# A change to a kernel

A Trainium2 kernel in raw Bass. Each change is traced through the code before it is run; then its result is given, and at the end why.

## The inputs

From the reference program:

~~~python
D_MODEL = 1024
BATCH = 1
SEQ = 512
DEPTH = 2
CHUNK = 64
EPS = 1e-6
HEAD_DIM = 64
ATTN_WIDTH = D_MODEL // 2
ATTN_HEADS = ATTN_WIDTH // HEAD_DIM
ROPE_DIM = HEAD_DIM // 4
ROPE_THETA = 500000.0
IDX_HEADS = 4
IDX_DIM = 64
IDX_SCALE = (IDX_DIM ** -0.5) * (IDX_HEADS ** -0.5)
TOPK_MAX = 256
QBLOCK = 64
CONV_WIDTH = D_MODEL // 2
CONV_GROUPS = 8
CONV_K = 3
N_BRANCH = 2
MLP_HIDDEN = 4 * D_MODEL
PROJ_SIZES = (ATTN_WIDTH, ATTN_WIDTH, ATTN_WIDTH, IDX_HEADS * IDX_DIM, IDX_DIM, IDX_HEADS,
              CONV_WIDTH, CONV_WIDTH, CONV_WIDTH, N_BRANCH * D_MODEL)
IN_COLS = sum(PROJ_SIZES)
DEPTH_2 = 1
ATTN_WIDTH_2 = D_MODEL // 2
ATTN_HEAD_DIM = 64
N_ATTN_HEADS = ATTN_WIDTH_2 // ATTN_HEAD_DIM
MLSTM_WIDTH = D_MODEL - ATTN_WIDTH_2
N_MLSTM_HEADS = 4
MLSTM_HEAD_DIM = MLSTM_WIDTH // N_MLSTM_HEADS
MLSTM_CHUNK = 64
CONV_WIDTH_2 = 4
DILATED_PATTERNS = ((128, 1), (512, 4), (2048, 16))
ATTN_BLOCK = 128
ATTN_SCALE = ATTN_HEAD_DIM ** -0.5
N_MOD = 6
def setup_inputs(seed=0):
    out = dict(first_inputs(seed))
    for name, value in second_inputs(seed + 1).items():
        if name != "x":
            out[name + "_2"] = value
    return out
def setup_inputs(seed=0):
    import zlib
    import numpy as np
    out = dict(_drawn_inputs(seed))
    spreads = {}
    factors = {'g_mix_2': 5.21,
     'b_conv_2': 64.0,
     'b_igate_2': 64.0,
     'q_norm_g_2': 8.0,
     'k_norm_g_2': 8.0,
     'mlstm_norm_g_2': 22.047,
     'g_ffn_2': 11.193}
    for name, (base, spread) in spreads.items():
        noise = np.random.default_rng([zlib.crc32(name.encode()), seed]).standard_normal(out[name].shape)
        drawn = base * np.exp(spread * noise) if base else spread * noise
        out[name] = __import__('jax').numpy.asarray(drawn.astype(out[name].dtype))
    for name, factor in factors.items():
        out[name] = (out[name] * factor).astype(out[name].dtype)
    return out
~~~

## The kernel

This version passes the check below. Parts that the changes do not touch are left out, as marked.

~~~python
import numpy as np
from contextlib import ExitStack
import concourse.bass as bass
from concourse import mybir
F32 = mybir.dt.float32
F32R = mybir.dt.float32r
ALU = mybir.AluOpType
ACT = mybir.ActivationFunctionType
AX_X = mybir.AxisListType.X
P = 128
S = 512
D = 1024
KT = D // P
LAYERS = 2
HEADS, HD = 8, 64
IDX_HEADS = 4
TOPK = min(256, S // 4)
ATT = HEADS * HD
AT = ATT // P
TT = S // P
MH = 4
CHUNKS = 4
D_FF = 2816
FF_TILES = [8, 8, 6]
EPS = 1e-6
NEG = -1.0e30
OUTSIDE = -2.0e38
TAKEN = -3.0e38
BLK = 2048
ROW, FIRST_FREE = 4 * S, 16512
B_IQ, B_IK, B_Q, B_K, B_V, B_CONV, B_G1, B_YCONV, B_G0, B_YATT, B_MIX, B_MLP = 0, 1, 2, 4, 6, 8, 14, 18, 20, 24, 26, 30
LAYER_BLOCKS = B_MLP + 8 * CHUNKS
C_QA, C_KA, C_VA, C_IF, C_QM, C_KM, C_VM, C_OG, C_OUT, C_FF = 0, 2, 4, 6, 7, 9, 11, 13, 15, 19
HEAD2_SLOTS = [t for t in range(2 * C_IF, 2 * C_OUT) if t != 2 * C_IF + 1]
F_ROW = 32
SECOND_BLOCKS = C_FF + sum(n + 4 for n in FF_TILES)
T_OUT = 2 * C_OUT
T_FF = T_OUT + 2 * KT
SECOND_BANKS = [t % 4 for t in range(T_OUT)] + [n % 2 for n in range(KT)] + [n % 4 for n in range(KT)]
SECOND_BANKS += [(t - T_FF) % 4 for t in range(T_FF, T_FF + 2 * (SECOND_BLOCKS - C_FF))]
BANK_USES = [SECOND_BANKS[:t].count(b) for t, b in enumerate(SECOND_BANKS)]
BLOCKS = LAYERS * LAYER_BLOCKS + SECOND_BLOCKS
def first_tile(j):
    return 2 * j + 2 * min(max(j - B_YCONV, 0), 2) + 2 * min(max(j - B_YATT, 0), 2)
LAYER_TILES = first_tile(LAYER_BLOCKS)
TRI = [0, 128, 384, 768, 1280]
TRT = [0, 512, 896, 1152, 1280]
ROPE_SLOT = [0, 1, 2, 4, 5, 6, 7, 8, 9, 10, 11]
ROPE_GROUPS = ((0, 3), (3, 7), (7, 11))
ROPE_TURN = (5, 9, 13)
ROTARY = HD // 4
ROPES = len(ROPE_SLOT)
LOGIT_SLOT = 7
TOPK_SLOT = [s for s in range(11, 30) if s not in (18, 19, 25)]
# ... lines 55 to 63 stand in the diff
LP_GMLP, LP_CONV, LP_GNEXT, LP_INNER, LP_LAST, LP_N = 0, 8, 20, 28, 29, 30
SP_GMIX, SP_GFFN, SP_GFIN, SP_BCONV, SP_WCONV, SP_QG, SP_KG, SP_MG, SP_BADA, SP_BI, SP_BF, SP_G0, SP_N = (
    0, 8, 16, 24, 32, 64, 65, 66, 70, 118, 119, 120, 128)
def nth(layer, per_layer, k, step=1):
    return layer * (per_layer * step) + k * step + step
def two_blocks(nc, weights, ada, c_rows, consts, rope, tri_bias, mult_bias, tri_mask, layer_params, params, x_in, selectors, out):
    with ExitStack() as ctx:
        def sb(name, shape, dt=F32, scope=ctx):
            return scope.enter_context(nc.sbuf_tensor(name, shape, dt))
        sb("front", [P, (ROW - FIRST_FREE % ROW) // 4])
        x = sb("x", [P, KT, S])
        a_hi = sb("a_hi", [P, KT, S], F32R)
        a_lo = sb("a_lo", [P, KT, S], F32R)
        w_raw = sb("w_raw", [P, 2, BLK])
        w_hi = sb("w_hi", [P, 2, BLK], F32R)
        w_lo = sb("w_lo", [P, 2, BLK], F32R)
        v = sb("v", [P, TT, ATT])
        y_hi = sb("y_hi", [P, AT, S], F32R)
        y_lo = sb("y_lo", [P, AT, S], F32R)
        g = sb("g", [P, KT, S])
        cs_rope = sb("cs_rope", [P, 2, S])
        mrows = sb("mrows", [F_ROW + MH, 2, S])
        kc = sb("kc", [P, K_N])
        rms = sb("rms", [P, S])
        mt = sb("mt", [P, S])
        one = ExitStack()
        q = sb("q", [P, AT, S], F32, one)
        k = sb("k", [P, AT, S], F32, one)
        iqk = sb("iqk", [P, 3, S], F32, one)
        pr = sb("pr", [P, TRI[TT]], F32, one)
        pt = sb("pt", [P, TRT[TT]], F32, one)
        one.close()
        two = ExitStack()
        b_hi = sb("b_hi", [P, KT, S], F32R, two)
        b_lo = sb("b_lo", [P, KT, S], F32R, two)
        two.close()
        one.enter_context(nc.sbuf_tensor("region_1", [P, 2 * KT * S], F32))
        ctx.enter_context(one)
        yc_all = sb("yc", [P, KT * S + 2 * TT * MH])
        bias = sb("bias", [P, TRI[TT]])
        rms_col = sb("rms_col", [P, 3 * TT])
        lp = sb("lp", [P, LP_N])
        sp = sb("sp", [P, SP_N])
        mod = sb("mod", [P, 48])
        gs = sb("gs", [P, 2 * KT])
        ada_s = sb("ada_s", [P, 2])
        iw = sb("iw", [P, TT, IDX_HEADS])
        top = sb("top", [P, 3, 8])
        peak = sb("peak", [P, 2, 4 * TT])
        warm = sb("warm", [P, 1])
        nudge = sb("nudge", [P, 1])
        acol = sb("acol", [P, 2, TT, MH])
        qcol = sb("qcol", [P, 3, 32])
        mcol = sb("mcol", [P, 4, MH, TT])
        mgain = sb("mgain", [P, MH])
        next_gain = sb("next_gain", [P, KT])
        shift_parts = sb("shift_parts", [P, KT, 2], F32R)
        shift_sum = sb("shift_sum", [P, 2])
        ps = [ctx.enter_context(nc.psum_tensor(f"ps{b}", [P, S], F32)) for b in range(8)]
        def sem(name):
            return ctx.enter_context(nc.semaphore(name))
        params_loaded = sem("params_loaded")
        x_loaded = [sem(f"x_loaded{e}") for e in range(4)]
        setup_loaded = sem("setup_loaded")
        w0_loaded = [sem(f"w0_loaded{e}") for e in range(3)]
        first_hi = sem("first_hi")
        warm_set = sem("warm_set")
        x_first = sem("x_first")
        sq_added = sem("sq_added")
        w_loaded = [sem(f"w_loaded{s}") for s in range(2)]
        w_hi_ready = sem("w_hi_ready")
        v_halves = sem("v_halves")
        w_lo_ready = sem("w_lo_ready")
        tile_done = sem("tile_done")
        bank_free = [sem(f"bank_free{b}") for b in range(4)]
        lp_loaded = sem("lp_loaded")
        x_ready = sem("x_ready")
        x_hi = sem("x_hi")
# ... lines 142 to 155 left out
        rope_turned = sem("rope_turned")
# ... lines 157 to 159 left out
        logits_done = sem("logits_done")
        logits_used = sem("logits_used")
# ... lines 162 to 168 left out
        masked = sem("masked")
# ... lines 170 to 174 left out
        pair_copied = sem("pair_copied")
# ... lines 176 to 183 left out
        ada_loaded = sem("ada_loaded")
        ada_used = sem("ada_used")
        c_loaded = sem("c_loaded")
        c_silu = sem("c_silu")
        second_loaded = sem("second_loaded")
        xm_ready = sem("xm_ready")
        xm_hi = sem("xm_hi")
        xm_split = sem("xm_split")
        shift_hi = sem("shift_hi")
        shift_split = sem("shift_split")
        shift_done = sem("shift_done")
        plain_used = sem("plain_used")
        plain_scaled = sem("plain_scaled")
        shift_copied = sem("shift_copied")
        shift_turned = sem("shift_turned")
        gate_hi = sem("gate_hi")
        gate_split = sem("gate_split")
        gate_scaled = sem("gate_scaled")
        qn_sq = sem("qn_sq")
        qn_ss = sem("qn_ss")
        qn_ms = sem("qn_ms")
        qn_root = sem("qn_root")
        qn_spread = sem("qn_spread")
        qn_turned = sem("qn_turned")
        qk_normed = sem("qk_normed")
        v2_ready = sem("v2_ready")
        mc_first = sem("mc_first")
        mc_ready = sem("mc_ready")
        mc_tanh = sem("mc_tanh")
        mc_silu = sem("mc_silu")
        mv_ready = sem("mv_ready")
        og_ready = sem("og_ready")
        row_hi = sem("row_hi")
        row_split = sem("row_split")
        f_ready = sem("f_ready")
        f_log = sem("f_log")
        m_rows = sem("m_rows")
        m_exp = sem("m_exp")
        a_turned = sem("a_turned")
        a_cols = sem("a_cols")
        m_bc = sem("m_bc")
        m_scores = sem("m_scores")
        m_gap = sem("m_gap")
        m_decay = sem("m_decay")
        m_probs = sem("m_probs")
        m_num = sem("m_num")
        m_sq = sem("m_sq")
        m_ms = sem("m_ms")
        m_root = sem("m_root")
        m_spread = sem("m_spread")
        m_turned = sem("m_turned")
        m_out = sem("m_out")
        m_hi = sem("m_hi")
        m_split = sem("m_split")
        silu_done = sem("silu_done")
        x_final = sem("x_final")
        stored = sem("stored")
        block = ctx.enter_context(nc.Block())
        yc = yc_all[:, 0:KT * S].rearrange("p (k t) -> p k t", k=KT)
        def wcols(t, slot, deep, kt, c0, n):
            return t[:, slot, :].rearrange("p (k c) -> p k c", k=deep)[:, kt, c0:c0 + n]
        rot_m, ident, ones, half = (kc[:, c:c + P] for c in (K_ROT, K_ID, K_ONES, K_HALF))
        iq, ik = iqk[:, 0:2, :], iqk[:, 2:3, :]
        pr2 = iqk[:, :, :].rearrange("p a b -> p (a b)")[:, 0:TRI[TT]]
        probs, turned_probs = (pr, pr2), (pt, pr)
        acc = yc[:, KT - 1, :]
        shift_row = g[0:2, 2, 0:2 * P]
        nms, nroot, ntmp = g[:, 2, :], g[:, 3, :], g[:, 6, :]
        ada_w = v
        c_row, *ada_p = (yc[:, c:c + 2, :].rearrange("p a b -> p (a b)") for c in (0, 2, 4))
        mv_end = TT * MH * (P + 2)
        mv = yc_all[:, 0:mv_end].rearrange("p (t h c) -> p t h c", t=TT, h=MH)
        mq, mk = yc_all[:, mv_end:].rearrange("p (h t) -> p h t", h=MH), g[:, 0:4, :]
        og = [cs_rope[:, 0, :], mt[:, :], iq[:, 0, :], iq[:, 1, :]]
        tri = cs_rope[:, 1, 0:P]
        sel, iw_rows = mrows[:, 0, :], mrows[0:MH, 1, :]
        row_a, row_b, row_e, row_g = g[0:MH, 6, :], g[0:MH, 7, :], mrows[0:MH, 1, :], rms[0:MH, :]
        row_parts, sel_parts = (b_hi[0:F_ROW + MH, e, :] for e in range(2))
# ... lines 262 to 268 stand in the diff
        num_bank = [ps[b][:, 0:2 * (P + 2)].rearrange("p (t c) -> p t c", t=2) for b in (3, 2)]
        rope_tiles = [iq[:, 0, :], iq[:, 1, :], ik[:, 0, :], *(q[:, i, :] for i in range(AT)), *(k[:, i, :] for i in range(AT))]
        rope_group = [g[:, 4, :], g[:, 5, :], g[:, 6, :]]
        def rotary(r, e):
            group = [r < end for _, end in ROPE_GROUPS].index(True)
            at = ROTARY * (2 * (r - ROPE_GROUPS[group][0]) + e)
            return rope_tiles[r][HD * e:HD * e + ROTARY, :], rope_group[group][at:at + ROTARY, :]
        first_sq = [ps[b][:, :] for b in (3, 4, 5, 7)] * 2
        def f32(ap):
            return ap.bitcast(F32)
        @block.sync
        def _(sync):
            for e in range(4):
                piece = slice(e * BLK // 4, (e + 1) * BLK // 4)
                sync.dma_start(w_raw[:, 0, piece], weights[0][:, piece]
                               ).then_inc(w0_loaded[e] if e < 3 else w_loaded[0], 16)
                if e == 0:
                    for n in range(2):
                        sync.dma_start(x[:, n, :], x_in[n * P:(n + 1) * P]).then_inc((x_first, x_loaded[0])[n], 16)
                else:
                    sync.dma_start(x[:, 2 * e:2 * e + 2, :], x_in[2 * e * P:2 * (e + 1) * P].rearrange(
                        "(n p) t -> p n t", p=P)).then_inc(x_loaded[e], 16)
            sync.dma_start(w_raw[:, 1, :], weights[1]).then_inc(w_loaded[1], 16)
            for dst, src in ((kc[:, :], consts), (cs_rope[:, :, :], rope), (bias[:, 0:P], tri_bias)):
                sync.dma_start(dst, src).then_inc(setup_loaded, 16)
            with sync.Fori(1, BLOCKS // 2) as pair:
                for s in range(2):
                    sync.wait_ge(w_lo_ready, pair * 8 + 4 * (s - 1))
                    sync.dma_start(w_raw[:, s, :], weights[bass.ds(pair * 2 + s, 1)].rearrange("a p n -> p (a n)")
                                   ).then_inc(w_loaded[s], 16)
            sync.wait_ge(w_lo_ready, 4 * (BLOCKS - 2))
            sync.dma_start(w_raw[:, 0, :], weights[BLOCKS - 1]).then_inc(w_loaded[0], 16)
            for n in range(KT):
                sync.wait_ge(x_final, n + 1)
                sync.dma_start(out[n * P:(n + 1) * P, :], x[:, n, :]).then_inc(stored, 16)
            sync.wait_ge(stored, 16 * KT)
        @block.gpsimd
        def _(pool):
            def low_piece(s, e):
                piece = slice(e * BLK // 4, (e + 1) * BLK // 4)
                nc.gpsimd.tensor_tensor(w_lo[:, s, piece], w_raw[:, s, piece], f32(w_hi[:, s, piece]), ALU.subtract
                                        ).then_inc(w_lo_ready, 1)
            for s in range(2):
                for e in range(4):
                    pool.wait_ge(first_hi, 4 * s + e + 1)
                    low_piece(s, e)
            def split(n, s):
                pool.wait_ge(w_hi_ready, n - 1)
                for e in range(4):
                    low_piece(s, e)
            with pool.Fori(1, BLOCKS // 2) as pair:
                for s in range(2):
                    split(pair * 2 + s, s)
            split(BLOCKS - 1, (BLOCKS - 1) % 2)
        @block.tensor
        def _(pe):
            def low_parts(L, first):
                waited = set()
                def low(kt, deep=KT):
                    part = kt * 4 // deep
                    if part not in waited:
                        waited.add(part)
                        pe.wait_ge(w_lo_ready, nth(L, 4 * LAYER_BLOCKS, first + part))
                return low
            def product(o, s, deep, depth, c0, m, hi, lo, low, tiles=1, between=None, at=5):
                for kt in range(depth):
                    low(kt, deep)
                    if between is not None and kt == at:
                        between()
                    wh, wl = wcols(w_hi, s, deep, kt, c0, m), wcols(w_lo, s, deep, kt, c0, m)
                    nc.tensor.matmul(o, wh, hi(kt), start=kt == 0, stop=False)
                    nc.tensor.matmul(o, wh, lo(kt), start=False, stop=False)
                    last = nc.tensor.matmul(o, wl, hi(kt), start=False, stop=kt == depth - 1)
                last.then_inc(tile_done, tiles)
            def tile(L, t, s, deep, c0, hi, lo, low, m=P, depth=None, uses=None, tiles=1, between=None, at=5):
                pe.wait_ge(bank_free[t % 4], nth(L, LAYER_TILES // 4, t // 4 if uses is None else uses))
                product(ps[t % 4][0:m, :], s, deep, depth or deep, c0, m,
                        lambda kt: hi[:, kt, :], lambda kt: lo[:, kt, :], low, tiles, between, at)
            def tile_pair(o, s, src, ready, low, depth=KT, deep=None):
                for kt in range(depth):
                    ready(kt)
                    low(kt, deep or depth)
                    for u in range(len(o)):
                        wh, wl = (wcols(w, s, deep or depth, kt, u * P, P) for w in (w_hi, w_lo))
                        nc.tensor.matmul(o[u], wh, src[0][:, kt, :], start=kt == 0, stop=False)
                        nc.tensor.matmul(o[u], wh, src[1][:, kt, :], start=False, stop=False)
                        last = nc.tensor.matmul(o[u], wl, src[0][:, kt, :], start=False, stop=kt == depth - 1)
                        if kt == depth - 1:
                            last.then_inc(tile_done, 1)
            def high_first(o, s, hi_ready, lo_ready, count, low):
                for kt in range(KT):
                    low(kt)
                    pe.wait_ge(hi_ready, count(kt))
                    parts = [[wcols(w, s, KT, kt, u * P, P) for w in (w_hi, w_lo)] for u in range(2)]
                    for u in range(2):
                        nc.tensor.matmul(o[u], parts[u][0], a_hi[:, kt, :], start=kt == 0, stop=False)
                        nc.tensor.matmul(o[u], parts[u][1], a_hi[:, kt, :], start=False, stop=False)
                    pe.wait_ge(lo_ready, count(kt))
                    for u in range(2):
                        last = nc.tensor.matmul(o[u], parts[u][0], a_lo[:, kt, :], start=False, stop=kt == KT - 1)
                        if kt == KT - 1:
                            last.then_inc(tile_done, 1)
            def token_tiles(L, t, s, tokens, half, low, uses):
                for tt in tokens:
                    b = (t + tt) % 4
                    if half == 0:
                        pe.wait_ge(bank_free[b], nth(L, LAYER_TILES // 4, uses(t + tt)))
                    for kt in range(AT):
                        low(kt, AT)
                        n = half * AT + kt
                        ah, al = (m[:, n, tt * P:(tt + 1) * P] for m in (a_hi, a_lo))
                        wh, wl = (wcols(w, s, AT, kt, 0, 4 * P) for w in (w_hi, w_lo))
                        nc.tensor.matmul(ps[b][:, :], ah, wh, start=n == 0, stop=False)
                        nc.tensor.matmul(ps[b][:, :], ah, wl, start=False, stop=False)
                        last = nc.tensor.matmul(ps[b][:, :], al, wh, start=False, stop=n == KT - 1)
                    if half == 1:
                        last.then_inc(tile_done, 1)
                if half == 0 and tokens[-1] == TT - 1:
                    last.then_inc(v_halves, 1)
            def sum_squares(L, which):
                pe.wait_ge(sq_summed, nth(L, 2, which))
                for tt in range(TT):
                    last = nc.tensor.matmul(ps[6][:, tt:tt + 1], acc[:, tt * P:(tt + 1) * P], ones[:, 0:1],
                                            start=True, stop=True)
                last.then_inc(ss_done, 1)
            def turn_rms(L, which):
                pe.wait_ge(rms_spread, nth(L, 2, which))
                for tt in range(TT):
                    last = nc.tensor.transpose(ps[6][:, tt * P:(tt + 1) * P], g[:, 2, tt * P:(tt + 1) * P], ident)
# ... lines 398 to 404 stand in the diff
                                            k[rows, pair, 0:(i + 1) * P], start=True, stop=True)
                last.then_inc(scores_done, 1)
            def transposes(L, h):
                pe.wait_ge(probs_ready, nth(L, HEADS, h))
                if h % 2:
                    pe.wait_ge(pt_ready, nth(L, HEADS, h - 1))
                for j in range(TT):
                    for i in range(j, TT):
                        last = nc.tensor.transpose(key_bank[j][:, (i - j) * P:(i - j + 1) * P],
                                                   probs[h % 2][:, TRI[i] + j * P:TRI[i] + (j + 1) * P], ident)
                last.then_inc(probs_turned, 1)
            def values(L, pair):
                pe.wait_ge(pt_ready, nth(L, HEADS, 2 * pair + 1))
                if pair > 0:
                    pe.wait_ge(pair_copied, nth(L, AT, pair - 1))
                for j in range(TT):
                    for e in range(2):
                        h = 2 * pair + e
                        last = nc.tensor.matmul(ps[7][HD * e:HD * e + HD, j * P:], v[:, j, h * HD:(h + 1) * HD],
                                                turned_probs[e][:, TRT[j]:TRT[j + 1]], start=j == 0, stop=j == TT - 1)
                last.then_inc(pair_done, 1)
            def beside(L, s):
                for group, (r0, r1) in enumerate(ROPE_GROUPS):
                    if s == ROPE_TURN[group]:
                        n = 2 * ROTARY * (r1 - r0)
                        if group == 0:
                            pe.wait_ge(iw_ready, nth(L, 1, 0))
                            pe.wait_ge(rms_ready, nth(L, 2, 0))
# ... lines 433 to 438 stand in the diff
                    for i in range(TT):
                        last = nc.tensor.transpose(ps[6][:, IDX_HEADS * i:IDX_HEADS * (i + 1)],
                                                   iw_rows[:, i * P:(i + 1) * P], ident[0:IDX_HEADS, 0:IDX_HEADS])
                    last.then_inc(iw_turned, 1)
                if LOGIT_SLOT <= s < LOGIT_SLOT + IDX_HEADS:
                    pair, part = divmod(s - LOGIT_SLOT, 2)
                    if s == LOGIT_SLOT:
# ... lines 446 to 451 stand in the diff
                                                ik[rows, 0, 0:(i + 1) * P], start=True, stop=True)
                    last.then_inc(logits_done, 1)
                pair, part = divmod(s - HEAD_SLOT, 4)
                if part == 0 and 1 <= pair <= AT:
                    if pair == 1:
                        pe.wait_ge(v_ready, nth(L, 1, 0))
                    values(L, pair - 1)
                if 0 <= pair < AT:
                    if part == 0 and pair == 0:
                        pe.wait_ge(roped[1], nth(L, 1, 0, 32 * AT))
                        pe.wait_ge(roped[2], nth(L, 1, 0, 32 * AT))
                        pe.wait_ge(logits_used, nth(L, IDX_HEADS, IDX_HEADS - 1))
                    if part < 2:
                        scores(L, pair, part)
                    else:
                        transposes(L, 2 * pair + part - 2)
            pe.wait_ge(warm_set, 1)
            for _ in range(WARM_UP):
                nc.tensor.matmul(ps[6][:, 0:2 * P], f32(b_hi[:, 0, 0:P]), f32(b_hi[:, 0, 0:2 * P]), start=True, stop=True)
            with pe.Fori(0, LAYERS) as L:
                for j in range(B_MLP):
                    s, t = j % 2, first_tile(j)
                    low = low_parts(L, 4 * j)
                    if j == B_IK:
                        tile(L, t, s, KT, 0, a_hi, a_lo, low, m=HD + IDX_HEADS, tiles=2,
                             between=lambda: sum_squares(L, 0), at=7)
                        beside(L, t)
                        beside(L, t + 1)
                    elif B_V <= j < B_CONV:
                        for u in range(2):
                            token_tiles(L, first_tile(B_V), s, (2 * u, 2 * u + 1), j - B_V, low, lambda n: n // 4)
                            beside(L, t + u)
                    elif B_YCONV <= j < B_G0 or B_YATT <= j < B_MIX:
                        if j == B_YATT:
                            for u in range(4):
                                pe.wait_ge(bank_free[(t + u) % 4], nth(L, LAYER_TILES // 4, (t + u) // 4))
                            tile_pair([ps[(t + u) % 4][:, :] for u in range(4)], s, (y_hi, y_lo),
                                      lambda kt: pe.wait_ge(y_split, nth(L, AT, kt)), low, depth=AT)
                            continue
                        if j == B_YCONV:
                            pe.wait_ge(cy_split, nth(L, AT, AT - 1))
                        for u in range(4):
                            tile(L, t + u, s, AT, u * P, y_hi, y_lo, low)
                            if u % 2 and j < B_G0:
                                beside(L, 2 * j + u // 2)
                    else:
                        src = (b_hi, b_lo) if j >= B_MIX else (a_hi, a_lo)
                        if j == B_IQ:
                            for u in range(2):
                                pe.wait_ge(bank_free[u], nth(L, LAYER_TILES // 4, 0))
                            high_first((ps[0][:, :], ps[1][:, :]), s, x_hi, x_split, lambda kt: nth(L, 2 * KT, kt), low)
                            beside(L, 0)
                            beside(L, 1)
                            continue
                        if j == B_MIX:
                            for u in range(2):
                                pe.wait_ge(bank_free[(t + u) % 4], nth(L, LAYER_TILES // 4, (t + u) // 4))
                            tile_pair([ps[(t + u) % 4][:, :] for u in range(2)], s, src,
                                      lambda kt: pe.wait_ge(merged_split, nth(L, KT, kt)), low)
                            continue
                        for u in range(2):
                            turn = (lambda: turn_rms(L, 0)) if j == B_Q and u == 0 else None
                            tile(L, t + u, s, KT, u * P, *src, low, between=turn, at=4)
                            if j < B_YATT:
                                beside(L, 2 * j + u)
                def chunk(c, first, last):
                    for b in range(8):
                        low = low_parts(L, c * 32 + 4 * (B_MLP + b))
                        if first and b == 0:
                            for u in range(2):
                                pe.wait_ge(bank_free[u], nth(L, LAYER_TILES // 4, first_tile(B_MLP) // 4))
                            tile_pair((ps[0][:, :], ps[1][:, :]), 0, (a_hi, a_lo),
                                      lambda kt: pe.wait_ge(x_split, nth(L, 2 * KT, KT + kt)), low)
                            sum_squares(L, 1)
                            continue
                        if b == 4:
                            for u in range(2):
                                pe.wait_ge(bank_free[u], nth(L, LAYER_TILES // 4, c * 4 + (first_tile(B_MLP) + 8) // 4))
# ... lines 530 to 642 left out
            def a_turns():
                pe.wait_ge(pt_ready, nth(L, HEADS, HEADS - 1))
# ... lines 645 to 727 left out
                    pe.wait_ge(y_split, nth(L, AT, AT - 1))
                pe.wait_ge(bank_free[n % 2], nth(L, LAYER_TILES // 4, BANK_USES[t]))
                product(ps[n % 2][:, :], j % 2, AT, AT, n % 4 * P, P, lambda kt: y_hi[:, kt, :], lambda kt: y_lo[:, kt, :],
                        lows[j - C_OUT])
            pe.wait_ge(mc_silu, 2 * MH)
            pe.wait_ge(mv_ready, 1)
            pe.wait_ge(a_cols, 1)
            m_products(0)
            attended(0)
            attended(1)
            for h in range(MH):
                if h + 2 < MH:
                    m_maxima(h + 2)
                m_values(h)
                if h + 1 < MH:
                    m_products(h + 1)
                    attended(h + 2)
            m_turn(0)
            m_turn(1)
            for n in range(5, KT):
                attended(n)
            m_turn(2)
            m_turn(3)
            for n in range(4):
                pe.wait_ge(bank_free[n], nth(L, LAYER_TILES // 4, BANK_USES[T_OUT + KT + n]))
            tile_pair([ps[n][:, :] for n in range(4)], (C_OUT + 2) % 2, (a_hi, a_lo),
                      lambda kt: pe.wait_ge(m_split, kt + 1), lows[2], depth=AT)
            for n in range(4):
                t = T_OUT + KT + 4 + n
                pe.wait_ge(bank_free[n], nth(L, LAYER_TILES // 4, BANK_USES[t]))
                product(ps[n][:, :], (C_OUT + 3) % 2, AT, AT, n * P, P, lambda kt: a_hi[:, kt, :], lambda kt: a_lo[:, kt, :],
                        lows[3])
            j, hid = C_FF, 0
            for nt in FF_TILES:
                for b in range(nt):
                    t = T_FF + 2 * (j - C_FF)
                    low = low_parts(L, 4 * j)
                    if j == C_FF:
                        plain_gates(j % 2, low)
                        j += 1
                        continue
                    if j == C_FF + 1:
                        for u in range(2):
                            pe.wait_ge(bank_free[2 + u], nth(L, LAYER_TILES // 4, BANK_USES[t + u]))
                        tile_pair((ps[2][:, :], ps[3][:, :]), j % 2, (a_hi, a_lo), normed_ready(1), low)
                        j += 1
                        continue
                    for u in range(2):
                        tile(L, SECOND_BANKS[t + u], j % 2, KT, u * P, a_hi, a_lo, low, uses=BANK_USES[t + u])
                    j += 1
                for b in range(4):
                    t = T_FF + 2 * (j - C_FF)
                    low = low_parts(L, 4 * j)
                    if b == 0:
                        for u in range(2):
                            pe.wait_ge(bank_free[SECOND_BANKS[t + u]], nth(L, LAYER_TILES // 4, BANK_USES[t + u]))
                        tile_pair([ps[SECOND_BANKS[t + u]][:, :] for u in range(2)], j % 2, (b_hi, b_lo),
                                  lambda kt: pe.wait_ge(h_split, nth(L, 8 * CHUNKS, hid + kt)), low, depth=nt, deep=KT)
                        j += 1
                        continue
                    for u in range(2):
                        tile(L, SECOND_BANKS[t + u], j % 2, KT, u * P, b_hi, b_lo, low, depth=nt, uses=BANK_USES[t + u])
                    j += 1
                hid += nt
        @block.scalar
        def _(act):
            def w_split(L, n, at=0):
                act.wait_ge(w_loaded[n % 2], nth(L, LAYER_BLOCKS // 2, at * 4 + n // 2, 16))
                nc.scalar.activation(w_hi[:, n % 2, :], w_raw[:, n % 2, :], ACT.Copy).then_inc(w_hi_ready, 1)
            def x_parts(n, gain, square_first=False):
                if square_first:
                    nc.scalar.activation(g[:, n % 2, :], x[:, n, :], ACT.Square).then_inc(x_sq, 1)
                nc.scalar.activation(a_hi[:, n, :], x[:, n, :], ACT.Copy, scale=gain).then_inc(x_hi, 1)
                if not square_first:
                    nc.scalar.activation(g[:, n % 2, :], x[:, n, :], ACT.Square).then_inc(x_sq, 1)
            def root(L, which):
                nc.scalar.activation(warm[:, :], ones[:, 0:1], ACT.Sqrt)
                act.wait_ge(ms_ready, nth(L, 2, which))
# ... lines 806 to 816 stand in the diff
            def turned(L, h):
                act.wait_ge(probs_turned, nth(L, HEADS, h))
                to = turned_probs[h % 2]
                nc.scalar.activation(to[:, TRT[0]:TRT[1]], ps[4][:, :], ACT.Copy)
                nc.scalar.activation(to[:, TRT[1]:TRT[2]], ps[5][:, 0:384], ACT.Copy)
                nc.scalar.activation(to[:, TRT[3]:TRT[4]], ps[5][:, 384:512], ACT.Copy)
                nc.scalar.activation(to[:, TRT[2]:TRT[3]], ps[6][:, 0:256], ACT.Copy)
                act.drain().then_inc(pt_ready, 1)
            def pair_out(L, pair):
                act.wait_ge(pair_done, nth(L, AT, pair))
                nc.scalar.activation(q[:, pair, :], ps[7][:, :], ACT.Copy).then_inc(pair_copied, 1)
            def y_high(L, i):
                act.wait_ge(pair_copied, nth(L, AT, i))
                nc.scalar.activation(y_hi[:, i, :], q[:, i, :], ACT.Copy).then_inc(y_hi_ready, 1)
            act.dma_start(sp[:, :], params).then_inc(params_loaded, 16)
            def first_piece(s, e):
                piece = slice(e * BLK // 4, (e + 1) * BLK // 4)
                nc.scalar.activation(w_hi[:, s, piece], w_raw[:, s, piece], ACT.Copy).then_inc(first_hi, 1)
            def first_square(n):
                if n > 3:
                    act.wait_ge(sq_added, n - 3)
                nc.scalar.activation(first_sq[n], x[:, n, :], ACT.Square).then_inc(x_sq, 1)
            for e in range(4):
                act.wait_ge(w0_loaded[e] if e < 3 else w_loaded[0], 16)
                first_piece(0, e)
                if e == 0:
                    act.wait_ge(params_loaded, 16)
                    act.wait_ge(x_first, 16)
                for n in (2 * e, 2 * e + 1):
                    if n != 0:
                        act.wait_ge(x_loaded[e], 16)
                    nc.scalar.activation(a_hi[:, n, :], x[:, n, :], ACT.Copy, scale=sp[:, SP_G0 + n:SP_G0 + n + 1]
                                         ).then_inc(x_hi, 1)
                if e > 0:
                    first_square(e - 1)
            act.wait_ge(w_loaded[1], 16)
            for e in range(4):
                first_piece(1, e)
                first_square(3 + e)
            first_square(KT - 1)
            act.wait_ge(setup_loaded, 16 * 3)
            def beside(L, s, t):
                b = t % 4
                if s < 2:
                    nc.scalar.activation(iq[:, s, :], ps[b][:, :], ACT.Copy).then_inc(bank_free[b], 1)
                    act.drain()
                for r in (0, 1) if s == 1 else [r for r, slot in enumerate(ROPE_SLOT) if slot + 1 == s > 2]:
                    group = [r < end for _, end in ROPE_GROUPS].index(True)
                    if r > 1:
                        act.wait_ge(qk_ready, nth(L, ROPES - 2, r - 2))
                    for e in range(2):
                        in_tile, in_group = rotary(r, e)
                        act.dma_start(in_group, in_tile).then_inc(rope_gathered[group], 16)
                for group, (r0, r1) in enumerate(ROPE_GROUPS):
                    if s == ROPE_SLOT[r1 - 1] + 3:
                        act.wait_ge(rope_turned, nth(L, len(ROPE_GROUPS), group))
                        for r in range(r0, r1):
                            for e in range(2):
                                in_tile, in_group = rotary(r, e)
                                act.dma_start(in_tile, in_group).then_inc(roped[group], 16)
                if s == 1:
                    act.wait_ge(x_split, nth(L, 2 * KT, KT - 1))
                    act.dma_start(lp[:, :], layer_params[bass.ds(L, 1)].rearrange("a p n -> p (a n)")
                                  ).then_inc(lp_loaded, 16)
                if 2 * B_CONV <= s < 2 * B_G1 and (s - 2 * B_CONV) % 6 >= 4:
                    i = 2 * ((s - 2 * B_CONV) // 6) + s % 2
                    act.wait_ge(cy_ready, nth(L, AT, i))
                    nc.scalar.activation(y_hi[:, i, :], g[:, 6 + s % 2, :], ACT.Copy).then_inc(cy_hi, 1)
                pair, part = divmod(s - HEAD_SLOT, 4)
                if part == 0 and 1 <= pair <= AT:
                    pair_out(L, pair - 1)
                if 0 <= pair < AT:
                    if part < 2:
                        exps(L, pair, part)
                    else:
                        turned(L, 2 * pair + part - 2)
                if s in Y_SLOT:
                    y_high(L, Y_SLOT.index(s))
# ... lines 895 to 1159 left out
        def _(dve):
# ... lines 1161 to 1242 left out
            def mask_scores(L, pair, part, scale):
                dve.wait_ge(scores_done, nth(L, HEADS, 2 * pair + part))
                nc.vector.memset(nudge[:, :], 0.0)
                for i, e in MASK_ORDER[part]:
                    nc.vector.tensor_tensor_reduce(out=probs[e][:, TRI[i]:TRI[i + 1]], in0=score_bank(i, e),
                                                   in1=bias[:, TRI[i]:TRI[i + 1]], scale=-scale, scalar=3.0e38,
                                                   op0=ALU.add, op1=ALU.min, accum_out=peak[:, e, i:i + 1]
                                                   ).then_inc(masked, 1)
            def normalise(L, h):
                e = h % 2
                dve.wait_ge(exps_done, nth(L, HEADS, h))
# ... lines 1254 to 1290 left out
            def beside(L, s, t):
                if s == 0:
                    norm(L, 0)
                if s == 5:
                    dve.wait_ge(iw_turned, nth(L, 1, 0))
                    nc.vector.tensor_copy(iw[:, :, :].rearrange("p a b -> p (a b)"), ps[6][:, 0:TT * IDX_HEADS])
                for group, (r0, r1) in enumerate(ROPE_GROUPS):
                    if s == ROPE_SLOT[r1 - 1] + 3:
                        n = 2 * ROTARY * (r1 - r0)
                        plain, swapped = rope_group[group][0:n, :], g[0:n, 7, :]
                        dve.wait_ge(rot_done, nth(L, len(ROPE_GROUPS), group))
# ... lines 1302 to 1304 left out
                        tt(plain, plain, swapped, ALU.add).then_inc(rope_turned, 1)
                if s == 2:
# ... lines 1307 to 1309 left out
                    iws = slice(HD, HD + IDX_HEADS)
                    nc.vector.scalar_tensor_tensor(iw_rows, ps[2][iws, :], (64 ** -0.5) * (IDX_HEADS ** -0.5),
# ... lines 1312 to 1319 left out
                if LOGIT_SLOT <= s < LOGIT_SLOT + IDX_HEADS:
                    pair, part = divmod(s - LOGIT_SLOT, 2)
                    dve.drain()
                    dve.wait_ge(logits_done, nth(L, IDX_HEADS, s - LOGIT_SLOT))
# ... lines 1324 to 1327 left out
                    last.then_inc(logits_used, 1)
# ... lines 1329 to 1333 left out
                    if s == LOGIT_SLOT + IDX_HEADS - 1:
# ... lines 1335 to 1337 left out
                if 2 * B_CONV <= s < 2 * B_G1:
                    if s == 2 * B_CONV:
                        dve.wait_ge(lp_loaded, nth(L, 1, 0, 16))
                        for group, (r0, r1) in enumerate(ROPE_GROUPS):
                            dve.wait_ge(roped[group], nth(L, 1, 0, 32 * (r1 - r0)))
# ... lines 1343 to 1794 left out
        for pair in range(2):
# ... lines 1796 to 1808 left out
    at = 0
# ... lines 1810 to 1823 left out
    def rows4(vec, at=0):
# ... lines 1825 to 1859 left out
~~~

## The check

Each version is built for the chip and then run in the instruction-level simulator with its race detector on. The run must end, and the outputs must be finite and agree with the reference within bounds. A version can fail by a data race, a semaphore race, a deadlock, NaN or inf, wrong values, a read of memory that it has not written, or a refusal by the build. The simulator fills memory that was never written with NaN and refuses most reads of bytes that still belong to an earlier tile.

## Change 1, to the kernel above

~~~diff
--- before.py
+++ after.py
@@ -55,9 +55,11 @@
 HEAD_SLOT = 31
 GATE_SLOT = [*range(2 * B_G1, 2 * B_YCONV), *range(2 * B_G0, 2 * B_YATT)]
 Y_SLOT = [40, 41, 43, 47]
-SCORE_ORDER = [[(3, 0), (3, 1), (1, 0)], [(1, 1), (2, 0), (2, 1), (0, 0), (0, 1)]]
+SCORE_ORDER = [[(3, 0), (3, 1)], [(1, 0), (1, 1), (2, 0), (2, 1), (0, 0), (0, 1)]]
 LOGIT_ORDER = [[(i, e) for i, e in part if i > 0] for part in SCORE_ORDER]
-MASK_ORDER = [[(3, 0), (3, 1), (1, 0)], [(2, 0), (0, 0), (1, 1), (2, 1), (0, 1)]]
+MASK_ORDER = [[(3, 0), (3, 1)], [(1, 0), (2, 0), (0, 0), (1, 1), (2, 1), (0, 1)]]
+FIRST_MASKS = len(MASK_ORDER[0])
+HEAD0_LAST = 2
 ADA_LOADED, ADA_SUMMED = (0, 5, 7, 10), (3, 6, 9, 12)
 K_ROT, K_ID, K_ONES, K_HALF, K_N = 0, 128, 256, 384, 512
 WARM_UP = 8
@@ -262,7 +264,7 @@
         key_bank = (ps[4][:, :], ps[5][:, 0:384], ps[6][:, 0:256], ps[5][:, 384:512])
         query_bank = (ps[5][:, 384:512], ps[6][:, 0:256], ps[5][:, 0:384], ps[4][:, :])
         def score_bank(i, e):
-            return {3: ps[4 + e][:, :], 2: ps[4 + e][:, 0:384], 1: ps[6][:, 256 * e:256 * e + 256],
+            return {3: ps[4 + e][:, :], 2: ps[4 + e][:, 0:384], 1: ps[6 + e][:, 0:256],
                     0: ps[4 + e][:, 384:512]}[i]
         gained_acc, gain_sq = yc[:, KT - 2, :], qcol[:, 2, 0:KT]
         m_bank, m_pr = (ps[3][:, :], ps[2][:, :], ps[7][:, :], ps[7][:, :]), (bias, pr)
@@ -398,7 +400,9 @@
                 last.then_inc(rms_turned, 1)
             def scores(L, pair, part):
                 if part == 1:
-                    pe.wait_ge(masked, nth(L, TT * HEADS, 2 * TT * pair + 2))
+                    pe.wait_ge(masked, nth(L, TT * HEADS, 2 * TT * pair + FIRST_MASKS - 1))
+                    if pair > 0:
+                        pe.wait_ge(pair_copied, nth(L, AT, pair - 1))
                 for i, e in SCORE_ORDER[part]:
                     rows = slice(HD * e, HD * e + HD)
                     last = nc.tensor.matmul(score_bank(i, e), q[rows, pair, i * P:(i + 1) * P],
@@ -433,6 +437,7 @@
                         pe.wait_ge(rope_gathered[group], nth(L, 1, 0, 32 * (r1 - r0)))
                         if group > 0:
                             pe.wait_ge(rope_turned, nth(L, len(ROPE_GROUPS), group - 1))
+                            pe.wait_ge(logits_used, nth(L, IDX_HEADS, 2 * group - 1))
                         nc.tensor.matmul(ps[7][0:n, :], rot_m[0:n, 0:n], rope_group[group][0:n, :], start=True, stop=True
                                          ).then_inc(rot_done, 1)
                 if s == ROPE_TURN[0]:
@@ -446,6 +451,8 @@
                         pe.wait_ge(roped[0], nth(L, 1, 0, 32 * 3))
                     else:
                         pe.wait_ge(logits_used, nth(L, IDX_HEADS, s - LOGIT_SLOT - 1))
+                    if pair == 1 and part == 1:
+                        pe.wait_ge(rope_turned, nth(L, len(ROPE_GROUPS), 1))
                     for i, e in LOGIT_ORDER[part]:
                         rows = slice(HD * e, HD * e + HD)
                         last = nc.tensor.matmul(score_bank(i, e), iq[rows, pair, i * P:(i + 1) * P],
@@ -806,11 +813,11 @@
                 nc.scalar.activation(rms_col[:, 8:12], rms_col[:, 4:8], ACT.Sqrt).then_inc(root_ready, 1)
             def exps(L, pair, part):
                 for n, (i, e) in enumerate(MASK_ORDER[part]):
-                    act.wait_ge(masked, nth(L, TT * HEADS, 2 * TT * pair + 3 * part + n))
+                    act.wait_ge(masked, nth(L, TT * HEADS, 2 * TT * pair + FIRST_MASKS * part + n))
                     row = probs[e][:, TRI[i]:TRI[i + 1]]
                     nc.scalar.activation(row, row, ACT.Exp, scale=-1.0, bias=peak[:, e, i:i + 1],
                                          accum_out=peak[:, e, 8 + i:9 + i])
-                    if part == 1 and n == 1:
+                    if part == 1 and n == HEAD0_LAST:
                         act.drain().then_inc(exps_done, 1)
                 if part == 1:
                     act.drain().then_inc(exps_done, 1)
~~~

### Trace

1. Hunks in order.
- Constants: (1,0) moves from part 0 to part 1 of `SCORE_ORDER` and `MASK_ORDER`; `LOGIT_ORDER` follows; `FIRST_MASKS` = 2; `HEAD0_LAST` = 2.
- `score_bank`: (1,1) moves from `ps[6][:, 256:512]` to `ps[7][:, 0:256]`; (1,0) stays in `ps[6][:, 0:256]`.
- `scores`: part 1 waits `masked` at offset `FIRST_MASKS - 1`, plus `pair_copied` when pair > 0.
- Rope matmul on ps7: groups 1 and 2 gain a `logits_used` wait.
- Logits: pair 1 part 1 gains a `rope_turned` wait.
- `exps`: `masked` offset `FIRST_MASKS * part + n`, and the head-0 signal at n == 2.

2. Operand shapes. Block (1,e) has 256 key columns, and TRI[2] - TRI[1] = 384 - 128 = 256, matching `ps[7][:, 0:256]`. It is 1 KiB of a 2 KiB bank. VectorE reads PSUM legally, and its other input is `bias` in SBUF, so each instruction has one PSUM tensor input. No SBUF grows. Both constants are defined at module level before use. This closes.

3. Do the mask counts still agree? Each pair has 2 + 6 = 8 masks, which is 2 * TT. For L=0, pair 0, PE part 1 waits `nth(0, 32, 1)` = 2, so (3,0) and (3,1) have been read. The following writes are (1,0) ps6, (1,1) ps7, (2,0) ps4, (2,1) ps5, (0,0) ps4 and (0,1) ps5. The two banks of part 0 are ps4 and ps5, both covered. Pair 3 waits 24 + 2 = 26, and in layer 1 pair 0 waits 34. ACT part 0 waits 1, 2; part 1 waits 3..8. These name exactly the mask just written, because `exps` enumerates the same `MASK_ORDER`. The counts close.

4. Is the early `exps_done` right? Head 0's part 1 entries are n = 0 (1,0), n = 1 (2,0), n = 2 (0,0); its row 3 was in part 0. The drain at n == 2 therefore follows all four head-0 rows. The end-of-part drain follows head 1. There are two increments per pair, matching `nth(L, HEADS, h)` in `normalise`.

5. Can part 0 of a later pair overwrite ps4 or ps5? In PE program order `values(L, pair - 1)` stands before `scores(L, pair, 0)` in the same slot and waits `pt_ready` for head 2(pair-1)+1. That increment is on an ACT drain after the copies from ps4, ps5 and ps6. The same wait covers ps6 for (1,0) in part 1.

For pair 0, the wait `logits_used` with index 3 shows DVE finished the last logits. This closes.

6. The new ps7 tenant against the attention value products. For pair 1: `values(0)` writes ps7, `pair_out` copies it and increments `pair_copied`. Part 1 of pair 1 waits `nth(L, 4, 0)` = 1, so the ACT read is complete before (1,1) lands. Pair 3 waits 3.

In the other direction, `values(pair)` writes ps7 after `pt_ready` of the pair's odd head, which follows `probs_turned`, `probs_ready`, `exps_done` and all eight `masked` counts. DVE has then read (1,1). Both directions close.

7. Can the new `pair_copied` wait hang? PE slot 35 issues `values(0)`, incrementing `pair_done`, then scores part 0. ACT slot 35 runs `pair_out(L, 0)` before `exps(L, 1, 0)` and waits only for `pair_done`. PE part 1 is slot 36. No dependence runs back from slot 36 to that copy, so no cycle appears.

8. The new ps7 tenant against rope. Group 0 turns at PE slot 5. Logits run at slots 7, 8, 9, 10.
- Slot 7, pair 0 part 0: (3,0), (3,1) in ps4 and ps5, after `roped[0]` reaches 96. Those DMAs were issued after ACT waited `rope_turned` for group 0, so DVE's read of ps7 is past.
- Slot 8, pair 0 part 1: (1,1) writes ps7, safe by the same order.
- Slot 9: group 1's matmul waits `logits_used` index 2*1-1 = 1, value 2. That is slot 8's consumption. The logits part 0 that follows avoids ps7.
- Slot 10: pair 1 part 1 waits `rope_turned` index 1, value 2, after group 1's result has been consumed.
- Slot 13: group 2 waits index 3, value 4, so slot 10's logits have been read.

In layer 1 every `nth` shifts by 4 or 3, with the same pairing. Races on ps7 close here.

9. Does slot 10 form a cycle? DVE's turn for group 1 is at `ROPE_SLOT[6] + 3` = 7 + 3 = 10. In `beside` that loop stands before the logits block. It needs `rot_done` from PE slot 9, which needs `logits_used` = 2 from DVE slot 8. PE then issues slot 10's logits and DVE consumes them after the turn. The chain is PE 9, DVE turn, PE 10, DVE logits. Group 2's new wait at slot 13 needs DVE slot 10. No cycle.

10. Before pair 0's part 1, ps7 has no `pair_copied` wait. In a layer, PE has waited `roped[2]` at 128 in slot 31; the group 2 DMAs follow `rope_turned` index 2, so ps7 is free. The first-layer squares in ps7 are long before, with the norm between. This closes for the two layers.

11. The second block reuses these helpers at `HEAD2_SLOTS`, and its driver lines and earlier ps7 users are left out. Printed pieces: `m_bank` gives ps7 to mLSTM heads 2 and 3, whose `m_maxima(h + 2)` stands after `attended(0)`, and `attended` waits on `y_split` for the last pair. That is after all scores. Whether some earlier hidden user of ps7 is ordered before pair 0 part 1 cannot be read; it stays a residual doubt, not a finding.

12. Do transposes overwrite unread head-1 scores? Head 0's `transposes` writes ps5 and ps6 after `probs_ready`. If the hidden tail of `normalise` signals it from DVE, the (1,1), (2,1) and (0,1) masks precede it in that FIFO queue. The (1,1) scores have left ps6 and `transposes` does not target ps7, so the new placement adds no overlap.

13. Two row tiles in one bank: e = 0 contracts partitions 0..63 and e = 1 partitions 64..127. The Trainium skill's PSUM page says different row tiles must not reach one bank together. Under the new map e = 0 uses ps4 and ps6, and e = 1 uses ps5 and ps7, so neighbours within a part never share a bank. `values` starts with j = 0 over the whole width, so leftover written bits from (1,1) are cleared for each half.

14. Hidden logits arithmetic, lines 1324 to 1327, presumably follows `LOGIT_ORDER`; for each i, e = 0 still precedes e = 1, so an accumulation seeded at e = 0 keeps its order. The actual lines are not shown.

15. Weighing: the riskiest new access is (1,1) in ps7. Within the layers it is closed by `pair_copied`, `logits_used`, `rope_turned` and `roped[2]`; the second block's earlier ps7 use is the only open place. No printed line shows a fault, so the forecast is a pass.

Verdict before the run: it passes the check (chance of passing: 84 in 100).

### Result

The version passed the check. It also gave the right result on a Trainium2 chip.

## Why change 1 passed

A near version failed with a data race:

~~~text
PsumBankConflict: PSUM bank conflict (core 0): PE WRITE(ps6) and the earlier PE WRITE(ps6) both use PSUM bank 6, partitions 0-31, and nothing orders them: the earlier instruction is PE instruction #192 and engine PE is only synchronized with PE instructions through #141. PSUM collision: two Tensor Engine matmuls from different row tiles (stationary operands at SBUF partitions 0 and 64, tiling mode 64x128) write the same PSUM bank quadrant (partitions 0-127 and 0-127) without ordering. The PE array runs different row tiles of one tiling mode concurrently; on trn2 this is NRT error 1004 (PSUM_COLLISION) at 4 or more fp32 columns per matmul and silently wrong sums at 1-2 columns.
[cut]
~~~

From that version to this one (the hunks that bear on the fault; one other is left out):

~~~diff
--- before.py
+++ after.py
@@ -56,8 +56,9 @@
 GATE_SLOT = [*range(2 * B_G1, 2 * B_YCONV), *range(2 * B_G0, 2 * B_YATT)]
 Y_SLOT = [40, 41, 43, 47]
-SCORE_ORDER = [[(3, 0), (3, 1), (1, 0), (1, 1)], [(2, 0), (2, 1), (0, 0), (0, 1)]]
+SCORE_ORDER = [[(3, 0), (3, 1)], [(1, 0), (1, 1), (2, 0), (2, 1), (0, 0), (0, 1)]]
 LOGIT_ORDER = [[(i, e) for i, e in part if i > 0] for part in SCORE_ORDER]
-MASK_ORDER = [[(3, 0), (3, 1), (1, 0), (1, 1)], [(2, 0), (0, 0), (2, 1), (0, 1)]]
+MASK_ORDER = [[(3, 0), (3, 1)], [(1, 0), (2, 0), (0, 0), (1, 1), (2, 1), (0, 1)]]
 FIRST_MASKS = len(MASK_ORDER[0])
+HEAD0_LAST = 2
 ADA_LOADED, ADA_SUMMED = (0, 5, 7, 10), (3, 6, 9, 12)
 K_ROT, K_ID, K_ONES, K_HALF, K_N = 0, 128, 256, 384, 512
@@ -264,5 +265,5 @@
         query_bank = (ps[5][:, 384:512], ps[6][:, 0:256], ps[5][:, 0:384], ps[4][:, :])
         def score_bank(i, e):
-            return {3: ps[4 + e][:, :], 2: ps[4 + e][:, 0:384], 1: ps[6][:, 256 * e:256 * e + 256],
+            return {3: ps[4 + e][:, :], 2: ps[4 + e][:, 0:384], 1: ps[6 + e][:, 0:256],
                     0: ps[4 + e][:, 384:512]}[i]
         gained_acc, gain_sq = yc[:, KT - 2, :], qcol[:, 2, 0:KT]
@@ -400,5 +401,7 @@
             def scores(L, pair, part):
                 if part == 1:
-                    pe.wait_ge(masked, nth(L, TT * HEADS, 2 * TT * pair + 1))
+                    pe.wait_ge(masked, nth(L, TT * HEADS, 2 * TT * pair + FIRST_MASKS - 1))
+                    if pair > 0:
+                        pe.wait_ge(pair_copied, nth(L, AT, pair - 1))
                 for i, e in SCORE_ORDER[part]:
                     rows = slice(HD * e, HD * e + HD)
@@ -435,4 +438,5 @@
                         if group > 0:
                             pe.wait_ge(rope_turned, nth(L, len(ROPE_GROUPS), group - 1))
+                            pe.wait_ge(logits_used, nth(L, IDX_HEADS, 2 * group - 1))
                         nc.tensor.matmul(ps[7][0:n, :], rot_m[0:n, 0:n], rope_group[group][0:n, :], start=True, stop=True
                                          ).then_inc(rot_done, 1)
@@ -448,4 +452,6 @@
                     else:
                         pe.wait_ge(logits_used, nth(L, IDX_HEADS, s - LOGIT_SLOT - 1))
+                    if pair == 1 and part == 1:
+                        pe.wait_ge(rope_turned, nth(L, len(ROPE_GROUPS), 1))
                     for i, e in LOGIT_ORDER[part]:
                         rows = slice(HD * e, HD * e + HD)
~~~

The place most likely to break is the pair (1,0), (1,1). `rows = slice(HD * e, HD * e + HD)` contracts them on partitions 0..63 and 64..127, two row tiles, and they are issued back to back in part 1. The new map, `1: ps[6 + e][:, 0:256]`, gives them ps6 and ps7. All e = 0 blocks then use ps4 or ps6 and all e = 1 blocks ps5 or ps7, so no two row tiles of these products meet in a bank.

The near version listed both in part 0 and kept `ps[6][:, 256 * e:256 * e + 256]`. Its message reports two PE writes to ps6 from stationary partitions 0 and 64 with no ordering; likely these two blocks, in the logits or the scores, since the message names no lines. Disjoint columns do not help: the message states the rule, and the Trainium skill's PSUM page agrees.

The earlier passing kernel shared ps6 too, but had (1,1) in part 1 behind `masked` or `logits_used`.

The move to ps7 creates new reuse. `pair_copied` holds (1,1) until the previous pair's values are copied out. The rope matmul waits `logits_used`, and the last logits part waits `rope_turned` for group 1.

The trace in hindsight. The forecast was right. Step 13 decided it: it applies the row-tile rule to the new banks, which is what the near version's message reports. Steps 6, 8 and 10 close the ps7 reuse that the new map creates within the layers, and step 9 finds no cycle.

Step 8 is false in "every `nth` shifts by 4 or 3": `roped[0]`, named in that step, shifts by 96, from 96 to 192; `logits_used` shifts by 4 and `rope_turned` by 3. Step 12's "writes ps5 and ps6" leaves out ps4, which `key_bank[0]` uses; its finding about ps7 stands.

Steps 11, 12 and 14 rested on left-out lines. The pass settles step 11's doubt about the second block for this run, and the right values settle step 14's.

To carry over. When score blocks are regrouped or moved between PSUM banks, list each block's stationary start partition and bank, and check that matmuls from different row tiles of one tiling mode never write the same PSUM bank quadrant without a wait or an explicit drain between them. Then check each wait that guards the newly used bank against its other users.
